# A change to a kernel

A Trainium2 kernel in raw Bass. Each change is traced through the code before it is run; then its result is given, and at the end why.

## The inputs

From the reference program:

~~~python
D_MODEL = 1024
BATCH = 1
SEQ = 1024
DEPTH = 2
DEC_BATCH = 8
DEC_SEQ = 8
PAST_LEN = 256
PAGE_SIZE = 128
MI_HEADS = 4
MI_DQK = 64
MI_DV = 128
MI_CHUNK = 64
GD_HEADS = 4
GD_DK = 128
GD_DV = 128
GD_CONV = 4
GD_CHUNK = 64
NSA_HEADS = 8
NSA_KV_HEADS = 2
HEAD_DIM = 64
CMP_BLOCK = 32
CMP_STRIDE = CMP_BLOCK // 2
CMP_HIDDEN = 256
SEL_BLOCK = 64
SEL_TOPN = 16
WINDOW = 512
FORCE_SCORE = 1e4
FOX_HEADS = 8
Q_BLOCK = 128
N_BUCKETS = 32
MAX_DISTANCE = 128
D_FF = 4 * D_MODEL
EPS = 1e-6
NEG_BIG = -1e30
N_EVEN = (DEPTH + 1) // 2
N_ODD = DEPTH // 2
MI_QKW = MI_HEADS * MI_DQK
MI_VW = MI_HEADS * MI_DV
GD_KW = GD_HEADS * GD_DK
GD_VW = GD_HEADS * GD_DV
GD_CONV_CH = 2 * GD_KW + GD_VW
EVEN_SPLITS = (MI_QKW, MI_QKW, MI_VW, MI_VW, MI_HEADS, MI_HEADS,
               GD_KW, GD_KW, GD_VW, GD_VW, GD_HEADS, GD_HEADS)
EVEN_MIX = MI_VW + GD_VW
NSA_KVW = NSA_KV_HEADS * HEAD_DIM
ODD_MIX = (NSA_HEADS + FOX_HEADS) * HEAD_DIM
kernel_name = 'hybrid_mlstm_gdn_nsa_fox_step'
~~~

The reference program's inputs, by name, type and shape:

~~~text
x_prompt: float32 [1, 1024, 1024]
x_sample: float32 [8, 8, 1024]
state_mlstm_c: float32 [1, 8, 4, 64, 128]
state_mlstm_n: float32 [1, 8, 4, 64]
state_mlstm_m: float32 [1, 8, 4]
state_gdn_s: float32 [1, 8, 4, 128, 128]
state_gdn_conv: float32 [1, 8, 3, 1536]
cache_nsa_kv: float32 [1, 20, 128, 4, 2, 64]
state_nsa_win: float32 [1, 8, 256, 2, 2, 64]
cache_fox_kv: float32 [1, 20, 128, 2, 8, 64]
cache_fox_logf: float32 [1, 20, 128, 8]
page_table: int32 [8, 2]
norm_mix: float32 [2, 1024]
norm_mlp: float32 [2, 1024]
norm_final: float32 [1024]
w_up: float32 [2, 1024, 4096]
w_down: float32 [2, 4096, 1024]
w_in_even: float32 [1, 1024, 3600]
w_out_even: float32 [1, 1024, 1024]
mi_b_i: float32 [1, 4]
mi_b_f: float32 [1, 4]
mi_norm: float32 [1, 512]
gd_conv_w: float32 [1, 4, 1536]
gd_a_log: float32 [1, 4]
gd_dt_bias: float32 [1, 4]
gd_norm: float32 [1, 128]
w_in_odd: float32 [1, 1024, 2848]
w_out_odd: float32 [1, 1024, 1024]
nsa_cmp_pos: float32 [1, 2, 32, 64]
nsa_cmp_w1: float32 [1, 2, 2048, 256]
nsa_cmp_w2: float32 [1, 2, 256, 64]
fox_b_f: float32 [1, 8]
rel_bias: float32 [32, 8]
~~~

## The kernel

This version passes the check below. Parts that the changes do not touch are left out, as marked.

~~~python
from contextlib import ExitStack, contextmanager
import numpy as np
import concourse.bass as bass
from concourse import mybir
F32 = mybir.dt.float32
F32R = mybir.dt.float32r
I32 = mybir.dt.int32
ALU = mybir.AluOpType
ACT = mybir.ActivationFunctionType
AX = mybir.AxisListType.X
P = 128
DM = 1024
KT = DM // P
NPROMPT = 1024
NB, NT = 8, 8
NS = NB * NT
TOK = NPROMPT + NS
CH = 364
TP = 3 * CH
NC = NPROMPT // P
# ... lines 21 to 27 left out
H = 8
# ... lines 29 to 31 left out
        self.sem, self.values, self.count, self.first = handle, values, 0, not values
# ... lines 33 to 38 left out
    def at(self, name):
        return 1 if self.first else self.values[name]
# ... lines 41 to 76 left out
def bank(ps, n):
    return ps[:, 512 * n:512 * (n + 1)]
# ... lines 79 to 84 left out
    return bass.AP(tensor=ROUNDED[ap.tensor.name], offset=ap.offset, ap=ap.ap)
HALVES = ((1, 0), (0, 1), (0, 0))
def keep_busy(pe, to, ident, n):
    for _ in range(n):
        pe.matmul(to[:, 0:P], ident[:], ident[:], start=True, stop=True)
# ... lines 90 to 101 left out
def stream(pr, name, ps, W, tiles, following=None, arrive=(), leave=(), norm=None, store=None, halves=(), first=False, ahead=None, stores=()):
# ... lines 103 to 105 left out
    with pr.stage(name, steps=["pe", "act", "dve"], sems=["w0", "w1", "high", "split", "arrive", "leave", "stored", "raw0", "raw1"] + (FIRST if following else []),
                  inherited=[sem for sem, _ in stores]) as (block, s):
        pe_, act_, dve_ = s["pe"], s["act"], s["dve"]
# ... lines 109 to 112 left out
        def need(e, who, name):
            e.wait_ge(on[who].sem, on[who].at(name))
# ... lines 115 to 229 left out
        def _(act):
# ... lines 231 to 238 left out
            if norm:
                if norm["total"] is not None:
                    need(act, "dve", "mean")
                    nc.scalar.activation(norm["r"], norm["r"], ACT.Sqrt).then_inc(act_.sem, act_.mark("root"))
                act.wait_ge(pe_.sem, pe_.at("spread"))
                nc.scalar.activation(norm["row"][:, 0:NPROMPT], row8, ACT.Copy).then_inc(act_.sem, act_.mark("row8"))
                nc.scalar.activation(norm["row"][:, NPROMPT:TP], row_end, ACT.Copy).then_inc(act_.sem, act_.mark("row"))
# ... lines 246 to 307 left out
def load_x(pr, I, xT, hn, plain, xin, junk, state, hist, wcol, gcols, rstd, C, ps, following):
    nc = pr.nc
    gcol, ident, gains = gcols[:, 0], C["ident"], state[0:40, 3072:3072 + P]
    hist_in, wrow = state[0:24, 0:1536], state[0:4, 1536:3072]
    with ExitStack() as c:
        with pr.stage("loadx", steps=["pe", "act", "dve", "pool"], sems=["x0", "x1", "x2", "x3", "pad", "state", "ident", "gains", "ones"] + FIRST) as (block, s):
# ... lines 314 to 316 left out
            def turned(i, j):
                return bank(ps, 2 * (i % 4) + j).rearrange("p (k t) -> p k t", k=4)[:, :, 0:token_rows(i)]
            @block.sync
            def _(sp):
                for i in range(NC + 1):
                    if i >= 4:
                        sp.wait_ge(pe_.sem, pe_.at(("turned", i - 4)))
# ... lines 324 to 334 left out
                    if i == 4:
                        sp.dma_start(hist_in, I["state_gdn_conv"][0].rearrange("b j c -> (b j) c")).then_inc(s["state"], 16)
                        sp.dma_start(wrow, I["gd_conv_w"][0]).then_inc(s["state"], 16)
                        first_load(sp, s, *following)
            @block.tensor
            def _(pe):
                for i in range(NC + 1):
# ... lines 342 to 353 left out
                    t.then_inc(pe_.sem, pe_.mark(("turned", i)))
# ... lines 355 to 357 left out
                pe.wait_ge(s["state"], 32)
# ... lines 359 to 366 left out
                t.then_inc(pe_.sem, pe_.mark("state"))
# ... lines 368 to 401 left out
            def _(dve):
# ... lines 403 to 416 left out
                for i in range(NC + 1):
                    r = token_rows(i)
                    dve.wait_ge(pe_.sem, pe_.at(("turned", i)))
                    for j in (0, 1):
                        g = gcol[:, 4 * j:4 * j + 4].unsqueeze(2).to_broadcast([P, 4, r])
                        step(("scaled", i, j), V.tensor_tensor(xT[:, 4 * j:4 * j + 4, P * i:P * i + r], turned(i, j), g, ALU.mult))
                    step(("plain", i), V.tensor_copy(plain[:, 4:8, P * i:P * i + r], turned(i, 1)))
# ... lines 424 to 428 left out
                dve.wait_ge(pe_.sem, pe_.at("state"))
# ... lines 430 to 433 left out
def mlstm(pr, I, O, C, Z, GC, RT, G, gam, blocks, bufs, ps):
# ... lines 435 to 438 left out
    Cs, Cb = room([P, 2, 2, 129]), room([P, NB, 2, 129])
# ... lines 440 to 447 left out
    batches = (slice(0, 5), slice(5, 7), slice(7, 9))
# ... lines 449 to 457 left out
    def cols(i):
        return slice(P * i, P * i + token_rows(i))
    def wide(i):
        return slice(P * i, P * i + (P if i < NC else TP - NPROMPT))
    def hp(h):
        return slice(64 * (h % 2), 64 * (h % 2) + 64)
# ... lines 464 to 471 left out
    with pr.stage("mlstm", steps=["pe", "act", "dve", "pool"], sems=["sel", "sel0", "masks", "later", "state", "blocks", "gam", "gate", "st"]) as (block, s):
        pe_, act_, dve_, pool_ = s["pe"], s["act"], s["dve"], s["pool"]
        @block.sync
        def _(sp):
# ... lines 476 to 491 stand in the diff
            for n in ("level", "block32"):
                sp.dma_start(C[n][:], I["c_" + n]).then_inc(s["later"], 16)
            sp.dma_start(C["sel"][:, 8:16], I["c_sel"][:, 8:16]).then_inc(s["later"], 16)
            sp.wait_ge(dve_.sem, dve_.at(("Cb", NB - 1)))
            for x in range(2):
                sl = slice(64 * x, 64 * x + 64)
                for b in range(NB):
                    sp.dma_start(O["s_mlstm_c"][0, b].rearrange("(y x) d v -> x d y v", x=2)[x], Cb[sl, b, :, 0:P]).then_inc(s["st"], 16)
                for y in range(2):
                    sp.dma_start(O["s_mlstm_n"][0, :, 2 * y + x, :].rearrange("b (d o) -> d b o", o=1), Cb[sl, :, y, P:P + 1],
                                 allow_slow_non_contiguous=True).then_inc(s["st"], 16)
            sp.wait_ge(dve_.sem, dve_.at(("C", NC - 1)))
            for x in range(2):
                sl = slice(64 * x, 64 * x + 64)
                sp.dma_start(O["p_mlstm_c"][0, 0].rearrange("(y x) d v -> x d y v", x=2)[x], Cs[sl, NC % 2, :, 0:P]).then_inc(s["st"], 16)
                sp.dma_start(O["p_mlstm_n"][0, 0].rearrange("(y x) (d o) -> x d y o", x=2, o=1)[x], Cs[sl, NC % 2, :, P:P + 1],
                             allow_slow_non_contiguous=True).then_inc(s["st"], 16)
# ... lines 509 to 511 left out
        def _(pe):
            def need(st, name):
                pe.wait_ge(st.sem, st.at(name))
# ... lines 515 to 519 left out
            keep_busy(pe, bank(ps, 4), C["ident"], 15)
# ... lines 521 to 550 left out
            def read_out(i):
# ... lines 552 to 557 left out
                else:
                    need(dve_, "cols")
                    need(dve_, "ends")
                    pe.wait_ge(s["state"], 16 * 6)
# ... lines 562 to 590 left out
            def turn_back(k):
# ... lines 592 to 594 left out
                if not k:
                    need(dve_, ("Cb", NB - 1))
# ... lines 597 to 626 left out
            keep_busy(pe, bank(ps, 0), C["ident"], 16)
            for k in (7, 8):
                turn_back(k)
            keep_busy(pe, bank(ps, 0), C["ident"], 14)
        @block.scalar
        def _(act):
            A = nc.scalar
            def need(st, name):
                act.wait_ge(st.sem, st.at(name))
# ... lines 636 to 668 left out
                step(("gate", h), A.activation(gate[:, h], gate[:, h], ACT.Copy, scale=gam[:, h:h + 1]))
            def high(k):
                i = order[k]
# ... lines 672 to 677 stand in the diff
            for i in range(NC):
                if i + 1 < NC:
                    prepare(i + 1)
# ... lines 681 to 697 left out
        def _(pool):
            E = nc.gpsimd
            def need(st, name):
                pool.wait_ge(st.sem, st.at(name))
# ... lines 702 to 705 left out
            pool.wait_ge(s["blocks"], 16)
            for y in (0, 1):
                step("qm" if y else "qm0", E.tensor_tensor(qm[:, y], qas[:, y].rearrange("p (o t) -> p o t", o=1).broadcast_to([P, NB, NS]),
                                                           blocks.rearrange("p (b t) -> p b t", b=NB), ALU.mult))
# ... lines 710 to 721 left out
        def _(dve):
# ... lines 723 to 725 left out
            def need(st, name):
                dve.wait_ge(st.sem, st.at(name))
# ... lines 728 to 761 left out
            def state(i):
                need(pe_, ("CU", i))
                if i == 0:
                    step(("C", i), V.tensor_copy(Cs[:, 1], CU))
# ... lines 766 to 769 left out
                    step(("C", i) if y else ("C0", i), V.scalar_tensor_tensor(out=Cs[:, (i + 1) % 2, y], in0=Cs[:, i % 2, y], scalar=ends[:, y, i:i + 1],
                                                                             in1=CU[:, y], op0=ALU.mult, op1=ALU.add))
# ... lines 772 to 774 left out
                    step(("Cb", b) if y else ("Cb0", b), V.scalar_tensor_tensor(out=Cb[:, b, y], in0=Cb[:, b, y], scalar=ends[:, y, 8 + b:9 + b],
                                                                                in1=CUb[:, y], op0=ALU.mult, op1=ALU.add))
# ... lines 777 to 863 left out
def deltanet(pr, I, O, C, Z, GC, RT, beta_rows, G, gam, W, following, bufs, ps):
# ... lines 865 to 870 left out
    Sb = Arena(bufs[2])([P, NB * 4, P])
    mt, at = long([P, NC, 4, P]), long([P, NC, 4, P])
    rings, blocks, sample = long([P, 4 * 512]), long([P, 3 * 1024]), long([P, 2560])
# ... lines 874 to 876 left out
    S, kd = (t[:, 0:1024].rearrange("p (a h t) -> p a h t", a=2, h=4) for t in sample2)
# ... lines 878 to 880 left out
    gate, turned = (flat_slots[:, 1024 * n:1024 * n + 1024].rearrange("p (a h t) -> p a h t", a=2, h=4) for n in (1, 3))
# ... lines 882 to 917 left out
    def cols(i):
        return slice(P * i, P * i + token_rows(i))
    def wide(i):
        return slice(P * i, P * i + (P if i < NC else TP - NPROMPT))
# ... lines 922 to 925 left out
    def own_columns(h, u):
        t = rings if h % 2 else blocks
        return bass.AP(tensor=t.tensor, offset=t.offset + NS * u, ap=[t.ap[0], [P + NT, NB], [1, NT]])
# ... lines 929 to 940 left out
    with pr.stage("delta", steps=["pe", "act", "dve", "pool"], sems=["state", "beta", "low", "lower", "inverse"] + [f"x{i}" for i in range(NC)] + ["out", "last", "gate0", "gate1"] + FIRST) as (block, s):
        pe_, act_, dve_, pool_ = s["pe"], s["act"], s["dve"], s["pool"]
        @block.sync
        def _(sp):
# ... lines 945 to 947 left out
            sp.dma_start(Sb, I["state_gdn_s"][0].rearrange("b h k v -> k (b h) v")).then_inc(s["state"], 16)
            def blocks_out(i):
                sp.wait_ge(dve_.sem, dve_.at(("mt", i)))
                for b in range(4):
                    w = slice(32 * b, 32 * b + 32)
# ... lines 953 to 974 left out
                blocks_out(i)
            blocks_in(1)
# ... lines 977 to 983 stand in the diff
                if k == 3:
                    inverse_out(1)
# ... lines 986 to 989 left out
                if k == NC:
                    sp.wait_ge(dve_.sem, dve_.at(("S", NC - 1)))
                    sp.dma_start(O["p_gdn_s"][0, 0].rearrange("h k v -> k h v"), S[:, NC % 2]).then_inc(s["last"], 16)
# ... lines 993 to 996 left out
        def _(pe):
            def need(st, name):
                pe.wait_ge(st.sem, st.at(name))
            def done(mm_, name):
                mm_.then_inc(pe_.sem, pe_.mark(name))
            def prepare(i):
                r, cc, k = token_rows(i), cols(i), order.index(i)
                if k:
                    if k == 1:
                        keep_busy(pe, bank(ps, 7), C["ident"], 5)
# ... lines 1007 to 1011 left out
                if k:
                    if k == 1:
                        keep_busy(pe, bank(ps, 7), C["ident"], 5)
# ... lines 1015 to 1046 left out
            def sample_rest():
                pe.wait_ge(s["state"], 16)
                keep_busy(pe, bank(ps, 7), C["ident"], 7)
                for h in hs:
                    need(act_, ("masked", h))
                    for b in range(NB):
                        m = pe.matmul(VOs[:, h], masked[h % 2][:, b], Sb[:, 4 * b + h], start=(h == 0 and b == 0), stop=False, skip_group_check=True)
# ... lines 1054 to 1086 left out
            def second(i):
                if i == 0:
                    need(dve_, ("Sb", 2))
                    keep_busy(pe, bank(ps, 5), C["ident"], 9)
# ... lines 1091 to 1108 left out
            def fourth(i):
                need(dve_, ("xt", i, 1))
                if i == 0:
                    need(dve_, ("Sb", NB - 1))
# ... lines 1113 to 1116 left out
            def new_values(i):
                for h in hs:
                    m = pe.matmul(VN[:, h], xt[:, i % 2, h], Z[:, 16 + h, cols(i)], start=(h == 0), stop=not i, skip_group_check=True)
                if i:
                    need(act_, ("nwt", i))
                    need(dve_, ("S", i - 1))
                    for h in hs:
                        m = pe.matmul(VN[:, h], nwt[:, h], S[:, i % 2, h], start=False, stop=True, skip_group_check=True)
                done(m, ("vn", i))
            def turn_back(k):
# ... lines 1127 to 1130 left out
                if k + 1 < NC:
                    need(dve_, ("S", k + 1))
                for h in hs:
                    m = pe.transpose(HT[k][:, h, 0:r], turned[0:r, k % 2, h, :], C["ident"][0:r, 0:r])
                done(m, ("HT", k))
            need(dve_, ("Sb", 0))
            need(dve_, ("D", NC - 1))
            need(act_, ("eg", NC - 1))
            keep_busy(pe, bank(ps, 0), C["ident"], 13)
# ... lines 1140 to 1143 left out
            for i in range(NC):
                more = i + 1 < NC
                new_values(i)
                if more:
# ... lines 1148 to 1155 stand in the diff
                    m = pe.matmul(SU[:, h], kd[:, i % 2, h], vn[:, h], start=True, stop=True)
                done(m, ("SU", i))
                if more:
# ... lines 1159 to 1162 left out
                for h in hs:
                    m = pe.matmul(to[:, h], at[:, i, h], vn[:, h], start=True, stop=not i)
                    if i:
                        m = pe.matmul(to[:, h], Z[:, 8 + h, cols(i)], S[:, i % 2, h], start=False, stop=True)
                    if h == 1 and more:
                        third(i + 1)
                done(m, ("O", i))
# ... lines 1170 to 1177 stand in the diff
            def need(st, name):
                act.wait_ge(st.sem, st.at(name))
            def step(name, ins):
# ... lines 1181 to 1278 left out
            def need(st, name):
                pool.wait_ge(st.sem, st.at(name))
# ... lines 1281 to 1339 left out
        def _(dve):
# ... lines 1341 to 1343 left out
            def need(st, name):
                dve.wait_ge(st.sem, st.at(name))
# ... lines 1346 to 1368 left out
                step(("at", i), V_.tensor_tensor(A, QKT[0:r, :, 0:r], D[:, :, 0:r], ALU.mult))
# ... lines 1370 to 1377 left out
            def eliminate(g, first_t, end):
                for t in range(first_t, end, -1):
                    c = t // 2
                    w = 16 - c
                    part = tmp[:, 0:t * w].rearrange("p (s t) -> p s t", t=w)
                    need(dve_, ("row", g, t + 1))
                    step(("part", g, t), V_.tensor_tensor(part, U[g][:, 0:t, t:t + 1].broadcast_to([P, t, w]), V[g][:, t:t + 1, c:16].broadcast_to([P, t, w]), ALU.mult))
                    need(dve_, ("part", g, t))
                    step(("row", g, t), V_.tensor_tensor(V[g][:, 0:t, c:16], V[g][:, 0:t, c:16], part, ALU.subtract))
            def turn_inverse(g):
                need(dve_, ("row", g, 1))
                step(("VT", g), V_.tensor_copy(VT[g], V[g].rearrange("p s t -> p t s")))
# ... lines 1390 to 1402 left out
            eliminate(0, 27, 0)
            turn_inverse(0)
            def new_state(b):
                e = NT * b + NT - 1
                need(pe_, ("SUb", b))
                for h in hs:
                    ins = V_.scalar_tensor_tensor(out=Sb[:, 4 * b + h, :], in0=Sb[:, 4 * b + h, :], scalar=egs[:, h, e:e + 1],
                                                  in1=SUs[b][:, h, :], op0=ALU.mult, op1=ALU.add)
                step(("Sb", b), ins)
            for b in range(4):
                new_state(b)
            strengths(1)
            eliminate(1, 31, 29)
# ... lines 1416 to 1422 left out
            def to_t1(i, l):
                need(pe_, ("t1", i, l))
                step(("t1", i, l), V_.tensor_tensor(t1, T1, spread(GC[:, i, 64:68], P), ALU.mult))
            def to_xt(i, l):
                need(pe_, ("xt", i, l))
                step(("xt", i, l), V_.tensor_tensor(xt[:, i % 2], xt[:, i % 2], XT, ALU.subtract))
            def to_x(i):
                need(pe_, ("x", i))
                step(("x5", i), V_.tensor_tensor(x[:, i % 2], x[:, i % 2], X, ALU.subtract))
            def scaled(k):
# ... lines 1433 to 1441 left out
                step(("hs", k), V_.tensor_tensor(turned[0:r, k % 2], result(k)[0:r], spread(fac[0:r, k], P), ALU.mult))
            def gated(k):
# ... lines 1444 to 1446 left out
                r = token_rows(i)
                step(("z", k), V_.scalar_tensor_tensor(out=Z[:, 16:20, cols(i)], in0=HT[k][:, :, 0:r], scalar=gam[:, 4:5], in1=gate[:, k % 2, :, 0:r],
# ... lines 1449 to 1463 stand in the diff
                    to_t1(i + 1, 0)
                need(pe_, ("SU", i))
                if i == 0:
                    step(("S", i), V_.tensor_copy(S[:, 1], SU))
                else:
                    for h in hs:
                        ins = V_.scalar_tensor_tensor(out=S[:, (i + 1) % 2, h], in0=S[:, i % 2, h], scalar=elast[:, i, h:h + 1],
                                                      in1=SU[:, h], op0=ALU.mult, op1=ALU.add)
# ... lines 1472 to 1498 stand in the diff
                gated(k)
def layer0_products(pr, I, O, C, hn, low, Z, zg, GC, RT, row, rstd, W, conv_state, gate_tile, G, beta_rows, saved, room, ps):
# ... lines 1501 to 1507 left out
    quarter = [slice(32 * q, 32 * q + 4) for q in range(4)]
# ... lines 1509 to 1532 left out
    with pr.stage("products", steps=["pe", "act", "dve", "pool"],
                  sems=["w0", "w1", "high", "split", "small", "keep", "saved", "beta", "st", "G0", "G1", "unit_rows"] + [f"unit{j}" for j in range(8)]) as (block, s):
        pe_, act_, dve_, pool_ = s["pe"], s["act"], s["dve"], s["pool"]
        sets = [ps[:, 1536 * k:1536 * (k + 1)].rearrange("p (c n) -> p c n", n=512)[:, :, 0:CH] for k in (0, 1)]
        view = {("product", g): sets[g % 2] for g in range(total)}
        row8, row_end, unit_sums, turned = ps[:, 3072:4096], bank(ps, 2)[:, CH:CH + TP - NPROMPT], bank(ps, 6)[:, 0:CH], bank(ps, 7)
# ... lines 1539 to 1541 left out
        def _(sp):
            sp.wait_ge(pool_.sem, pool_.at("gate_zero"))
            for q, c0 in enumerate([1536, 1540, 3592, 3596]):
                sp.dma_start(raw[:, 1, :, 32 * q:32 * q + 4], w[:, c0:c0 + 4].rearrange("(k p) m -> p k m", p=P),
                             allow_slow_non_contiguous=True).then_inc(s["w1"], 16)
# ... lines 1547 to 1555 left out
            sp.dma_start(m0, I["state_mlstm_m"][0].rearrange("b h -> h b"), allow_slow_non_contiguous=True).then_inc(s["small"], 16)
# ... lines 1557 to 1560 left out
            def unit_spread(j):
                sp.dma_start(spread_in[j], bass.AP(tensor=unit_rows.tensor, offset=TP * j, ap=[[0, P], [1, TP]])).then_inc(s[f"unit{j}"], 16)
            for g in range(3, total):
# ... lines 1564 to 1581 left out
                if g == 12:
                    sp.wait_ge(dve_.sem, dve_.at("m_out"))
                    sp.dma_start(O["p_mlstm_m"].rearrange("a b h -> (b h) a"), mout[:, 0:1]).then_inc(s["st"], 16)
                    sp.dma_start(O["s_mlstm_m"][0].rearrange("b h -> h b"), mout[:, 1:1 + NB], allow_slow_non_contiguous=True).then_inc(s["st"], 16)
# ... lines 1586 to 1620 left out
            def need(st, name):
                pe.wait_ge(st.sem, st.at(name))
# ... lines 1623 to 1685 left out
            def need(st, name):
                act.wait_ge(st.sem, st.at(name))
# ... lines 1688 to 1738 left out
            def need(st, name):
                dve.wait_ge(st.sem, st.at(name))
# ... lines 1741 to 1771 left out
                step("sp", V.scalar_tensor_tensor(out=R["g"], in0=R["g"], scalar=0.0, in1=R["t2"], op0=ALU.max, op1=ALU.add))
# ... lines 1773 to 1915 left out
def mlp_fourteen(pr, I, layer, ps, W, wslots, rawn, hid, xT, x, u, row, gx, norm, ending, saved=None):
# ... lines 1917 to 2000 left out
    with pr.stage(f"mlp{layer}", steps=["pe", "act", "dve", "pool"],
                  sems=["second", "w0", "w1"] + stores + [f"op{m}{b}" for m in order for b in (0, 1)] + [f"stored{y}" for y in range(8)]) as (block_, s_):
        pe_, act_, dve_, pool_ = s_["pe"], s_["act"], s_["dve"], s_["pool"]
        @block_.sync
        def _(sp):
            def need(st, name):
                sp.wait_ge(st.sem, st.at(name))
# ... lines 2008 to 2085 left out
        def _(pe):
            def need(st, name):
                pe.wait_ge(st.sem, st.at(name))
# ... lines 2089 to 2094 left out
            for i in range(NC + 1):
                m = pe.matmul(sums[0:width[i], i:i + 1], norm["total"][:, P * i:P * i + width[i]], W["ones"][:, 0:1], start=True, stop=True)
            done(m, "sums")
            def plain(k, t):
                return slice(TP * k + hw * t, TP * k + hw * t + hw)
# ... lines 2100 to 2112 left out
            for i in range(NC + 1):
                dst = row8[:, P * i:P * i + P] if i < NC else row_end[:, 0:NS]
                m = pe.matmul(dst, W["ones"][0:width[i]], norm["diag"][0:width[i], i, 0:width[i]], start=True, stop=True)
# ... lines 2116 to 2163 left out
                    done(mm, ("N", d, m, i))
            for s, m in jobs:
                if s < G:
# ... lines 2167 to 2173 stand in the diff
                st_wait(pe_, ("plain", 0) if j < 2 else ("plain", 1, 0))
                return
            s, m = jobs[j - 4]
# ... lines 2177 to 2181 left out
        def _(act):
            A = nc.scalar
            def need(st, name):
                act.wait_ge(st.sem, st.at(name))
# ... lines 2186 to 2211 left out
            def squared(n, t):
                c = slice(hw * t, hw * t + hw)
                need(dve_, ("final", n, t))
                step(("squared", n, t), A.activation(square_of(n, t), xT[:, n, c], ACT.Square))
            def scaled(n, t):
                c = slice(hw * t, hw * t + hw)
# ... lines 2218 to 2228 left out
            step("root", A.activation(norm["r"], norm["r"], ACT.Sqrt))
# ... lines 2230 to 2232 left out
            for i in range(NC + 1):
                ins = A.activation(norm["diag"][:, i, :], norm["ident"][:], ACT.Copy, scale=norm["r"][:, i:i + 1])
# ... lines 2235 to 2238 left out
            step("row8", A.activation(norm["row"][:, 0:NPROMPT], row8, ACT.Copy))
            step("row", A.activation(norm["row"][:, NPROMPT:TP], row_end, ACT.Copy))
# ... lines 2241 to 2271 left out
            def need(st, name):
                pool.wait_ge(st.sem, st.at(name))
# ... lines 2274 to 2322 left out
            def need(st, name):
                dve.wait_ge(st.sem, st.at(name))
# ... lines 2325 to 2514 left out
def panel_load(sp, sem, panel, n, x):
    c0, m = PANELS[n]
    rows = panel["w"][512 * x:512 * (x + 1)].rearrange("(k p) m -> p k m", p=P)
    if n == 1:
        sp.dma_start(panel["raw"][:, x, :, 0:280], rows[:, :, c0:c0 + 280]).then_inc(sem, 16)
        sp.dma_start(panel["raw"][:, x, :, 280:288], rows[:, :, FF0:FF0 + 8], allow_slow_non_contiguous=True).then_inc(sem, 16)
    else:
        sp.dma_start(panel["raw"][:, x], rows[:, :, c0:c0 + m]).then_inc(sem, 16)
def panel_split(nc, pool, sem, done, panel, n, x):
    blocks = 3 if n == 1 else 4
# ... lines 2525 to 2533 left out
def token_major(pr, I, O, W, xs, panel, total, rstd, stage_buf, gates, ones, ahead, stored, gx, ident, ps):
    nc = pr.nc
    units = [(n, i) for n in range(4) for i in range(NC + 1)]
    NSL = 4
    with pr.stage("tokmajor", steps=["pe", "act", "dve"],
                  sems=["w0", "w1", "first0", "first1", "first2", "first3", "halves", "hist", "rowvalid", "pages", "ahead_raw", "ahead_high", "ahead_low"]) as (block, s):
        pe_, act_, dve_ = s["pe"], s["act"], s["dve"]
# ... lines 2541 to 2703 left out
def tables(pr, I, O, C, W, T, mix, foxsel, w1, arena, ps):
# ... lines 2705 to 2707 left out
    NU, NSL, UNITS = 12, 4, 384
    X = [arena([P, 8, UNITS + 2]) for _ in range(2)]
    windows, tin = arena([P, H, 256]), arena([P, NSL, 2, 256])
# ... lines 2711 to 2723 left out
    with pr.stage("tables", steps=["pe", "act", "dve"],
                  sems=["w", "bf", "pages", "gs", "st", "new", "ld", "byd", "windows", "bydT", "windowsT", "rows", "foxsel", "ahead"] + [f"t{k}" for k in range(NSL)]) as (block, s):
        pe_, act_, dve_ = s["pe"], s["act"], s["dve"]
        @block.sync
        def _(sp):
            def need(st, name):
                sp.wait_ge(st.sem, st.at(name))
            def tokens(u):
# ... lines 2732 to 2738 left out
                for g in range(2):
                    page = sp.value_load(W["pages"][0:1, 2 * (u - 4) + g:2 * (u - 4) + g + 1], min_val=0, max_val=NPOOL - 1)
                    src = I["cache_nsa_kv"][0, bass.ds(page, 1), :, 0:2].rearrange("o (q w) a g d -> q w (o a g d)", w=2)
                    sp.dma_start(tin[64 * g:64 * g + 64, u % NSL], src).then_inc(st, 16)
            sp.dma_start(bf, bass.AP(tensor=I["fox_b_f"].tensor, offset=0, ap=[[0, P], [1, 8]])).then_inc(s["bf"], 16)
# ... lines 2744 to 2753 left out
            sp.dma_start(windows, bass.AP(tensor=byd.tensor, offset=0, ap=[[1, P], [3 * P, H], [1, 256]])).then_inc(s["windows"], 16)
            sp.wait_ge(s["bydT"], 16)
            sp.dma_start(windowsT, bass.AP(tensor=bydT.tensor, offset=1, ap=[[1, P], [3 * P, H], [1, 256]])).then_inc(s["windowsT"], 16)
            for u in range(5, NU):
                tokens(u)
            for b in range(NB):
                for g in range(2):
                    page = sp.value_load(W["pages"][0:1, 2 * b + g:2 * b + g + 1], min_val=0, max_val=NPOOL - 1)
                    sp.dma_start(L[:, g, b, :], I["cache_fox_logf"][0, bass.ds(page, 1)].rearrange("o t h -> t (o h)")).then_inc(s["pages"], 16)
            sp.wait_ge(s["st"], 16)
            for b in range(NB):
                sp.dma_start(FN[NT * b:NT * (b + 1), PAST:TK], O["s_fox_logf"][0, b].rearrange("t h -> h t"),
                             allow_slow_non_contiguous=True).then_inc(s["new"], 16)
            for h in range(H):
                sp.dma_start(gS[NT * h:NT * (h + 1)], W["gates"].rearrange("(b t) (h c) -> h t b c", t=NT, c=3)[h],
                             allow_slow_non_contiguous=True).then_inc(s["gs"], 16)
# ... lines 2770 to 2782 left out
        def _(pe):
            def need(st, name):
                pe.wait_ge(st.sem, st.at(name))
            def done(m, name):
                m.then_inc(pe_.sem, pe_.mark(name))
            def turned(u):
                pe.wait_ge(s[f"t{u % NSL}"], landed[u])
                if u >= 2:
                    need(act_, ("X", u - 2))
                for n in range(4):
                    for w in range(2):
                        m = pe.matmul(bank(ps, u % 2)[64 * w:64 * w + 64, P * n:P * (n + 1)], tin[:, u % NSL, w, 64 * n:64 * n + 64], C["ident"][:], start=True, stop=True)
                done(m, ("X", u))
# ... lines 2796 to 2805 left out
            def distances():
# ... lines 2807 to 2811 left out
                    c0 = 97 - 16 * (n - 9)
                    m = pe.matmul(bank(ps, 7)[:, 8 * n:8 * n + 8], oh[:, c0:c0 + P], relx, start=True, stop=True)
                done(m, "c")
            def near(q):
                if q == 0:
                    pe.wait_ge(s["windows"], 16)
                    need(dve_, "F")
                    need(dve_, "byd")
                done(pe.matmul(bank(ps, 2 + q), turn, windows[:, 2 * q:2 * q + 2, :].rearrange("p h n -> p (h n)"), start=True, stop=True), ("near", q))
            def blocks_turned():
                need(dve_, "Bc")
                need(dve_, "bydT")
                for h in range(H):
                    m = pe.transpose(bank(ps, 6 + h // 4)[0:16, P * (h % 4):P * (h % 4 + 1)], Bc[:, h, :], C["ident"][:])
                done(m, "BcT")
            def near_up(q):
                if q == 0:
# ... lines 2829 to 2841 stand in the diff
            turned(4)
            turned(5)
# ... lines 2844 to 2846 left out
            for u in range(6, NU):
                if u >= NU - 3:
                    keep_busy(pe, bank(ps, 7), C["ident"], 4)
                turned(u)
            keep_busy(pe, bank(ps, 7), C["ident"], 4)
# ... lines 2852 to 2878 left out
        def _(act):
            A = nc.scalar
            def need(st, name):
                act.wait_ge(st.sem, st.at(name))
# ... lines 2883 to 2886 left out
            for kv in range(2):
                for x in range(2):
                    act.dma_start(w2[kv][:, :, 64 * x:64 * x + 64], I["nsa_cmp_w2"][0, kv].rearrange("(m q) d -> q m d", q=P)).then_inc(s["w"], 16)
                for x in range(2):
                    act.dma_start(X[kv][:, :, UNITS + x:UNITS + x + 1], I["nsa_cmp_pos"][0, kv].rearrange("(x a w o) d -> x (w d) a o", x=2, w=2, o=1)[x],
                                  allow_slow_non_contiguous=True).then_inc(s["w"], 16)
# ... lines 2893 to 2918 left out
            def need(st, name):
                dve.wait_ge(st.sem, st.at(name))
# ... lines 2921 to 3000 left out
def fox_attention(pr, I, O, C, W, T, mix, two, rest, ps):
# ... lines 3002 to 3046 left out
    with pr.stage("fox", steps=["pe", "act", "dve", "pool"], sems=["v0", "v1", "ahead", "copy0", "copy1", "row0", "row1"]) as (block, s):
        pe_, act_, dve_, pool_ = s["pe"], s["act"], s["dve"], s["pool"]
        MISC = bank(ps, 7)
        def S(n):
            return bank(ps, n % 3)
# ... lines 3052 to 3108 left out
        def _(pe):
            def need(st, name):
                pe.wait_ge(st.sem, st.at(name))
            def scores(n):
# ... lines 3113 to 3115 left out
                cols = slice(512 * q + c, 512 * q + 512)
                keys = slice(P * kt, P * (kt + 1))
# ... lines 3118 to 3123 left out
                pe.matmul(S(n)[:, c:512], r32(piece(x, KA)[:, keys]), r32(piece(x, QA)[:, cols]), start=True, stop=False)
                diagonal = kt >= 4 * q
                mm = pe.matmul(S(n)[:, c:512], r32(piece(x, KB)[:, keys]), r32(piece(x, QB)[:, cols]), start=False, stop=not diagonal)
                if diagonal:
                    mm = pe.matmul(S(n)[:, c:c + P], r32(MK[:, 0, :]), r32(MK[:, 2, :]), start=False, stop=True)
# ... lines 3129 to 3148 left out
                pe.transpose(MISC[0:4, 0:P], nm[:, h % 2, 4 * q:4 * q + 4], C["ident"][:]).then_inc(pe_.sem, pe_.mark(("nr", h, q)))
# ... lines 3150 to 3163 left out
            def blend(j, q):
                need(dve_, ("out", units.index((2 * j + 1, q))))
                for v in turned[:1]:
# ... lines 3167 to 3172 left out
            mixed, turned = [], []
            for x in (0, 1):
                for j in range(4):
                    for i in range(4 * x, 4 * x + 4):
                        t = pe.transpose(ps[:, 1024 * j + P * i:1024 * j + P * (i + 1)], tk[:, i, P * j:P * (j + 1)], C["ident"][:])
                    t.then_inc(pe_.sem, pe_.mark(("kf", j, x)))
# ... lines 3179 to 3185 stand in the diff
                maxima(m)
            turn(0, 0)
            turned.insert(0, (0, 0))
# ... lines 3189 to 3194 stand in the diff
                if n + 2 < N:
                    scores(n + 2)
                if n < N:
                    for m in at_step[n]:
                        maxima(m)
                for v, t in turn_step.items():
                    if t == n:
                        turn(*v)
                        turned.insert(0, v)
# ... lines 3204 to 3209 left out
        def _(act):
            def need(st, name):
                act.wait_ge(st.sem, st.at(name))
# ... lines 3213 to 3233 left out
            for n in range(N + 1):
                if n < N:
# ... lines 3236 to 3240 left out
                    nc.scalar.activation(prob[:, n % 3, c:512], S(n)[:, c:512], ACT.Exp).then_inc(act_.sem, act_.mark(("exp", n)))
# ... lines 3242 to 3284 left out
            def need(st, name):
                dve.wait_ge(st.sem, st.at(name))
# ... lines 3287 to 3352 left out
def nsa_attention(pr, I, O, C, W, T, mix, wflat, two, rest, ps):
# ... lines 3354 to 3412 left out
    with pr.stage("nsa", steps=["pe", "act", "dve", "pool"],
                  sems=["v", "far", "qs1", "qs2", "vc", "sample", "copy_k0", "copy_k1", "copy0", "copy1", "copy2", "row0", "row1", "row2"]) as (block, s):
        pe_, act_, dve_, pool_ = s["pe"], s["act"], s["dve"], s["pool"]
        MISC = bank(ps, 7)
        def S(n):
            return bank(ps, n % 3)
# ... lines 3419 to 3473 left out
        def _(pe):
            def need(st, name):
                pe.wait_ge(st.sem, st.at(name))
# ... lines 3477 to 3524 left out
                pe.transpose(MISC[0:16, 0:P], nm[:, u % 2, :], C["ident"][:]).then_inc(pe_.sem, pe_.mark(("nr", u)))
# ... lines 3526 to 3549 left out
            mixed, turned = [], []
            for x, kind in enumerate(("sel", "win")):
                for i in range(NC):
                    t = pe.transpose(turned_keys(kind)[:, P * i:P * (i + 1)], rows[kind][:, i, :], C["ident"][:])
                t.then_inc(pe_.sem, pe_.mark(("turned", kind)))
# ... lines 3555 to 3585 left out
        def _(act):
            def need(st, name):
                act.wait_ge(st.sem, st.at(name))
# ... lines 3589 to 3625 left out
            for n in range(N + 1):
                if n < N:
# ... lines 3628 to 3636 left out
                    nc.scalar.activation(prob[0:r, n % 3, :], S(n)[0:r], ACT.Exp).then_inc(act_.sem, act_.mark(("exp", n)))
# ... lines 3638 to 3683 left out
            def need(st, name):
                dve.wait_ge(st.sem, st.at(name))
# ... lines 3686 to 3800 left out
def sample_load(sp, I, place, b, pages_, what, sem):
    foxs, pages, wins = place
    one, four = slice(P * what, P * (what + 1)), slice(512 * what, 512 * (what + 1))
    for g in range(2):
        sp.dma_start(pages[:, g, one], I["cache_nsa_kv"][0, bass.ds(pages_[g], 1), :, 2 + what].rearrange("o t g d -> t (o g d)")).then_inc(sem, 16)
        sp.dma_start(foxs[:, g, four], I["cache_fox_kv"][0, bass.ds(pages_[g], 1), :, what].rearrange("o t h d -> t (o h d)")).then_inc(sem, 16)
    sp.dma_start(wins[:, :, one], I["state_nsa_win"][0, b, :, what].rearrange("(g t) k d -> t g (k d)", t=P)).then_inc(sem, 16)
def sample_attention(pr, I, O, C, W, T, mix, wflat, following, arena, ps):
# ... lines 3809 to 3822 left out
    with pr.stage("sample", steps=["pe", "act", "dve", "pool"], sems=["k0", "k1", "k2", "k3", "v0", "v1", "v2", "v3",
                                                                       "new", "same", "mask"] + FIRST) as (block, s):
        pe_, act_, dve_, pool_ = s["pe"], s["act"], s["dve"], s["pool"]
        KT = [bank(ps, n).rearrange("p (x k) -> p x k", x=2) for n in (0, 1)]
        S = ps[:, 1024:2560].rearrange("p (k n) -> p k n", k=3)
# ... lines 3828 to 3834 left out
        def rows(y):
            return slice(NS * (y % 2), NS * (y % 2) + NS)
# ... lines 3837 to 3842 left out
        def _(sp):
# ... lines 3844 to 3865 left out
            sp.dma_start(same, I["c_blocksample"].rearrange("b n -> n b"), allow_slow_non_contiguous=True).then_inc(s["same"], 16)
# ... lines 3867 to 3871 left out
        def _(pe):
            def need(st, name):
                pe.wait_ge(st.sem, st.at(name))
# ... lines 3875 to 3879 left out
            def turn_keys(p, tiles):
                for t in tiles:
# ... lines 3882 to 3887 stand in the diff
                        need(turner[t + 4], ("kT", p - 1, t + 4))
                        if t == 1 and p >= 2:
# ... lines 3890 to 3894 left out
            def scores(p):
# ... lines 3896 to 3902 left out
                for k in range(2):
                    for y in (0, 1):
                        pe.matmul(S[rows(y), k, 0:TK], Qn[:, 2 * p + y, :], kT[:, y, k, :], start=True, stop=True)
                for y in (0, 1):
                    pe.matmul(Sc[rows(y)], Qn[:, 2 * p + y, :], kcS[:, 2 * p + y, :], start=True, stop=True)
                for j in range(4):
                    for y in (0, 1):
                        pe.matmul(S[rows(y), 2, 0:TK], Qf[:, j, 2 * p + y, :], kT[:, y, 2 + j, :], start=(j == 0), stop=False, skip_group_check=True)
                for y in (0, 1):
                    m = pe.matmul(S[rows(y), 2, 0:TK], C["foxsel"][:, 2 * p + y, :], FS[:], start=False, stop=True, skip_group_check=True)
# ... lines 3913 to 3948 left out
            keep_busy(pe, bank(ps, 2), C["ident"], 8)
# ... lines 3950 to 3956 left out
            for p in range(pairs):
                if p + 1 < pairs:
                    scores(p + 1)
# ... lines 3960 to 3965 stand in the diff
                m = pe.transpose(TURNED[:, k, :], pnew[:, k].rearrange("p b t -> p (b t)"), C["ident"][0:NS, 0:NS])
            done(m, "pnew")
            keep_busy(pe, bank(ps, 2), C["ident"], 8)
# ... lines 3969 to 3983 left out
            keep_busy(pe, bank(ps, 2), C["ident"], 5)
        @block.scalar
        def _(act):
            A = nc.scalar
            def need(st, name):
                act.wait_ge(st.sem, st.at(name))
# ... lines 3990 to 3996 left out
            def turned(p):
                need(pe_, ("turn0", p))
                if p:
                    need(pe_, ("pv", p - 1))
                step(("pT", p), A.activation(pT[:, 0:4, :], PT[0], ACT.Copy))
# ... lines 4002 to 4009 left out
            for p in range(pairs):
                if p:
                    turned(p - 1)
# ... lines 4013 to 4018 left out
                for k in range(4):
                    src = S[:, k, 0:TK] if k < 3 else Sc
# ... lines 4021 to 4025 left out
            turned(pairs - 1)
# ... lines 4027 to 4036 left out
            def need(st, name):
                pool.wait_ge(st.sem, st.at(name))
# ... lines 4039 to 4061 left out
        def _(dve):
# ... lines 4063 to 4065 left out
            def need(st, name):
                dve.wait_ge(st.sem, st.at(name))
# ... lines 4068 to 4095 left out
            def turned(p):
                need(pe_, ("turn", p))
                if p:
                    need(pe_, ("pv", p - 1))
                step(("pT", p), V.tensor_copy(pT[:, 4:7, :], PT[1]))
            for p in range(pairs):
# ... lines 4102 to 4105 left out
                v = S[:, 0:2, P:TK]
                step(("bias", p, 0), V.tensor_tensor(v, v, Bs2.rearrange("p (o k) -> p o k", o=1).broadcast_to([P, 2, P + NT]), ALU.add))
                v = S[:, 2, PAST:TK]
# ... lines 4109 to 4121 stand in the diff
                need(act_, ("exp", p))
                step(("rec", p), V.reciprocal(cf, rs))
                need(dve_, ("rec", p))
# ... lines 4125 to 4131 left out
            turned(pairs - 1)
# ... lines 4133 to 4144 left out
def layer1(pr, I, O, C, xT, hn, wslots, row, rstd, gx, ps):
# ... lines 4146 to 4148 left out
    with ExitStack() as c:
# ... lines 4150 to 4177 left out
        with ExitStack() as c2:
            w1 = c2.enter_context(nc.sbuf_tensor("cmp_w1", [P, 2, 16, 256], F32))
            with nc.sbuf_tensor("raw2", [P, 2, KT, P], F32) as raw:
                Wq = {"raw": raw, "half": [wslots[:, 0:2], wslots[:, 2:4]], "ones": C["ones"], "ident": C["ident"]}
                stream(pr, "queries", ps, Wq, tiles, ahead=ahead, stores=stores,
                       leave=[(w1[:, kv], I["nsa_cmp_w1"][0, kv].rearrange("(a q) m -> q a m", q=P)) for kv in range(2)],
                       norm=dict(total=None, r=rstd, diag=qflat[:, 6 * TP:6 * TP + (NC + 1) * P].rearrange("p (i n) -> p i n", n=P), row=row[:], lows=[], ident=C["ident"]))
# ... lines 4185 to 4197 left out
        pe_, act_, dve_ = s["pe"], s["act"], s["dve"]
# ... lines 4199 to 4315 left out
def program(nc, I, O, values):
    pr = Program(nc, values)
    with ExitStack() as c:
        xT = two_ways(nc, c, "xT", [P, KT, TP])
        C = {}
        for n in ("ident", "ones"):
            C[n] = c.enter_context(nc.sbuf_tensor("sb_" + n, list(I["c_" + n].shape), F32))
        ps = c.enter_context(nc.psum_tensor("ps", [P, 8 * 512], F32))
        row = two_ways(nc, c, "row", [P, TP])
        rstd = c.enter_context(nc.sbuf_tensor("rstd", [P, NC + 1], F32))[:]
# ... lines 4326 to 4386 left out
~~~

## The check

Each version is built for the chip and then run in the instruction-level simulator with its race detector on. The run must end, and the outputs must be finite and agree with the reference within bounds. A version can fail by a data race, a semaphore race, a deadlock, NaN or inf, wrong values, a read of memory that it has not written, or a refusal by the build. The simulator fills memory that was never written with NaN and refuses most reads of bytes that still belong to an earlier tile. The race detector takes semaphore waits and drains, with what follows from them, as order. Queue order serves between TensorE's matmuls and transposes, except in the row-tile case below; on another engine it does not order a compute instruction's write after an earlier compute instruction's read, whatever the distance. It also counts as data races, when nothing orders them, two engines on one PSUM bank and 32-partition quadrant, reads included; two matmuls from different row tiles of one tiling mode into one bank and quadrant; and two Pool instructions in which different Q7 cores both read or both write the same 16 partitions, the cores being counted from each operand's start partition. A wait on an engine's compute instruction covers its earlier compute instructions. Most reads of SBUF or PSUM bytes last written under another tensor's name are refused, padding included.

## Change 1, to the kernel above

~~~diff
--- before.py
+++ after.py
@@ -476,16 +476,11 @@
             sp.dma_start(C["sel"][:, 4:8, 0:64], I["c_sel"][:, 4:8, 0:64]).then_inc(s["sel"], 16)
             for n in ("maskS", "maskP"):
                 sp.dma_start(C[n][:], I["c_" + n]).then_inc(s["masks"], 16)
-            sp.dma_start(blocks, bass.AP(tensor=I["c_blocksample"].tensor, offset=0, ap=[[0, P], [1, NB * NS]])).then_inc(s["blocks"], 16)
-            for x in range(2):
-                sl = slice(64 * x, 64 * x + 64)
-                for y in range(2):
-                    sp.dma_start(Cb[sl, :, y, P:P + 1], I["state_mlstm_n"][0, :, 2 * y + x, :].rearrange("b (d o) -> d b o", o=1),
-                                 allow_slow_non_contiguous=True).then_inc(s["state"], 16)
             for x in range(2):
                 sl = slice(64 * x, 64 * x + 64)
                 sp.dma_start(Cb[sl].rearrange("p b y v -> p (b y) v")[:, :, 0:P], I["state_mlstm_c"][0].rearrange("b (y x) d v -> x d (b y) v", x=2)[x]) \
                     .then_inc(s["state"], 16)
+            sp.dma_start(blocks, bass.AP(tensor=I["c_blocksample"].tensor, offset=0, ap=[[0, P], [1, NB * NS]])).then_inc(s["blocks"], 16)
             sp.dma_start(gam[:, 0:4], I["mi_norm"][0].rearrange("(h v) -> v h", v=P), allow_slow_non_contiguous=True).then_inc(s["gam"], 16)
             sp.dma_start(gam[:, 4:5], I["gd_norm"].rearrange("a v -> v a")).then_inc(s["gam"], 16)
             sp.dma_start(gate, G[0:4].rearrange("h p t -> p h t")).then_inc(s["gate"], 16)
@@ -672,6 +667,11 @@
                 need(dve_, ("z", k))
                 step(("high", k), A.activation(r32(Z[:, 0:4, wide(i)]), Z[:, 4:8, wide(i)], ACT.Copy))
             act.dma_start(C["sel"][:, 0:4], I["c_sel"][:, 0:4]).then_inc(s["sel0"], 16)
+            for x in range(2):
+                sl = slice(64 * x, 64 * x + 64)
+                for y in range(2):
+                    act.dma_start(Cb[sl, :, y, P:P + 1], I["state_mlstm_n"][0, :, 2 * y + x, :].rearrange("b (d o) -> d b o", o=1),
+                                  allow_slow_non_contiguous=True).then_inc(s["state"], 16)
             prepare(NC)
             prepare(0)
             squares(NC)
@@ -977,7 +977,7 @@
             inverse_out(0)
             sp.wait_ge(pe_.sem, pe_.at(("t1s", 2)))
             inverse_in(0)
-            sp.wait_ge(dve_.sem, dve_.at(("Sb", NB - 1)))
+            sp.wait_ge(dve_.sem, dve_.at(("Sb", 6)))
             sp.dma_start(O["s_gdn_s"][0].rearrange("b h k v -> k (b h) v"), Sb).then_inc(s["out"], 16)
             sp.wait_ge(s["out"], 16)
             for k in range(NC + 1):
@@ -1148,8 +1148,7 @@
                     first(i + 1)
                 need(act_, ("vn", i))
                 need(pool_, ("kd", i))
-                if i:
-                    need(dve_, ("S", i - 1))
+                need(dve_, ("S", i - 1) if i else ("Sb", 6))
                 if i >= 2:
                     need(dve_, ("z", i - 2))
                 for h in hs:
@@ -1170,8 +1169,10 @@
                 if more:
                     fourth(i + 1)
             for k in range(NC - 2, NC + 1):
+                if k == NC - 1:
+                    keep_busy(pe, bank(ps, 6), C["ident"], 7)
                 turn_back(k)
-            keep_busy(pe, bank(ps, 6), C["ident"], 14)
+            keep_busy(pe, bank(ps, 6), C["ident"], 18)
         @block.scalar
         def _(act):
             A = nc.scalar
@@ -1449,15 +1450,14 @@
                                                        op0=ALU.mult, op1=ALU.mult))
             to_t1(0, 0)
             new_state(4)
+            to_x(0)
+            to_xt(0, 0)
+            new_state(7)
+            to_t1(0, 1)
             new_state(5)
-            to_x(0)
-            eliminate(1, 29, 28)
-            to_xt(0, 0)
-            to_t1(0, 1)
+            to_xt(0, 1)
             new_state(6)
-            to_xt(0, 1)
-            new_state(7)
-            eliminate(1, 28, 24)
+            eliminate(1, 29, 25)
             for i in range(NC):
                 more = i + 1 < NC
                 if more:
@@ -1472,27 +1472,31 @@
                     step(("S", i), ins)
                 if more:
                     if i == 0:
-                        eliminate(1, 24, 21)
+                        eliminate(1, 25, 24)
                     if i == 1:
-                        eliminate(1, 15, 13)
+                        eliminate(1, 16, 14)
+                    if i == 2:
+                        eliminate(1, 5, 3)
                     to_x(i + 1)
                     to_xt(i + 1, 0)
-                    if i == 0:
-                        eliminate(1, 21, 20)
-                    if i == 1:
-                        eliminate(1, 13, 12)
+                    if i < 2:
+                        eliminate(1, 24 - 10 * i, 23 - 10 * i)
+                    if i == 2:
+                        eliminate(1, 3, 2)
                     to_t1(i + 1, 1)
-                    if i == 1:
-                        eliminate(1, 12, 11)
+                    if i < 2:
+                        eliminate(1, 23 - 10 * i, 22 - 10 * i)
+                    if i == 2:
+                        eliminate(1, 2, 0)
+                        turn_inverse(1)
                     to_xt(i + 1, 1)
                 if i == 0:
-                    eliminate(1, 20, 15)
+                    eliminate(1, 22, 16)
                 if 1 <= i < NC - 1:
                     gated(i - 1)
                 scaled(i)
                 if i == 1:
-                    eliminate(1, 11, 0)
-                    turn_inverse(1)
+                    eliminate(1, 12, 5)
             gated(NC - 2)
             scaled(NC)
             for k in (NC - 1, NC):
@@ -2167,7 +2171,7 @@
                     up(s, m)
                 else:
                     downward(s - G, m)
-            keep_busy(pe, bank(ps, 4), norm["ident"], 24 if layer == 0 else 8)
+            keep_busy(pe, bank(ps, 4), norm["ident"], 24)
         def freed(st_wait, job):
             j = at_job[job]
             if j < 4:
@@ -2829,13 +2833,14 @@
                     pe.wait_ge(s["windowsT"], 16)
                 need(dve_, ("B", q))
                 done(pe.matmul(bank(ps, 2 + q), turn, windowsT[:, 2 * q:2 * q + 2, :].rearrange("p h n -> p (h n)"), start=True, stop=True), ("up", q))
-            keep_busy(pe, bank(ps, 3), C["ident"], 14)
+            keep_busy(pe, bank(ps, 3), C["ident"], 20)
             turned(0)
             distances()
             turned(1)
             forget_rows()
             turned(2)
             turned(3)
+            keep_busy(pe, bank(ps, 3), C["ident"], 14)
             for q in range(4):
                 near(q)
             blocks_turned()
@@ -3179,7 +3184,7 @@
             for j in (1, 2, 3):
                 need(act_, ("kf", j))
                 need(dve_, ("kf", j))
-                keep_busy(pe, bank(ps, 2 * j), C["ident"], 4)
+                keep_busy(pe, bank(ps, 2 * j), C["ident"], 5)
             need(act_, "MK")
             need(dve_, ("pattern", 0, QM))
             for m in at_step[-1]:
@@ -3189,6 +3194,7 @@
             turn(0, 1)
             turned.insert(0, (0, 1))
             need(act_, ("kf", 0))
+            keep_busy(pe, S(2), C["ident"], 6)
             scores(0)
             scores(1)
             for n in range(N + 1):
@@ -3882,6 +3888,8 @@
                     y, n = t // 3, t % 3
                     if n == 0:
                         keys_there(2 * p + y)
+                    if (p, t) == (0, 2):
+                        keep_busy(pe, bank(ps, 2), C["ident"], 5)
                     if t >= 2:
                         need(turner[t - 2], ("kT", p, t - 2))
                     elif p:
@@ -3960,6 +3968,8 @@
                 turn_weights(p)
                 if p + 2 < pairs:
                     turn_keys(p + 2, range(6))
+                else:
+                    keep_busy(pe, bank(ps, 0), C["ident"], 5)
                 values(p)
             need(pool_, ("pnew", pairs - 1))
             for k in range(3):
@@ -4109,13 +4119,13 @@
                 step(("bias", p, 2), V.tensor_tensor(v, v, mask2, ALU.add))
                 v = Sc[:, 7:15]
                 step(("bias", p, 3), V.tensor_tensor(v, v, Bcs2, ALU.add))
+                if p:
+                    turned(p - 1)
                 need(dve_, ("bias", p, 3))
                 if p:
                     need(act_, ("exp", p - 1))
                 step(("max0", p), V.tensor_reduce(nmx[:, 0:3], S[:, :, 0:TK], AX, ALU.max, negate=True))
                 step(("max", p), V.tensor_reduce(nmx[:, 3:4], Sc, AX, ALU.max, negate=True))
-                if p:
-                    turned(p - 1)
                 if p + 1 < pairs:
                     for t in (1, 2, 3):
                         keep(p + 1, t)
~~~

### Trace

1. Inventory, in diff order.
- mlstm sync: the `blocks` load moves after the two big `Cb` loads; four narrow `Cb[..., P:P+1]` loads leave this queue (sems `state`, `blocks`).
- mlstm scalar: the same four loads are issued there, still `state` += 16.
- delta sync: the wait before the `Sb` store becomes `("Sb", 6)`.
- delta tensor: SU gets a `("Sb", 6)` wait at i = 0; `keep_busy` into bank 6 before `turn_back(7)`, and 14 becomes 18 at the end.
- delta vector: `new_state` order becomes 4, 7, 5, 6; `eliminate(1, ...)` is cut differently; `turn_inverse(1)` moves to i = 2.
- mlp: 24 fillers for both layers, bank 4.
- tables: 20 fillers instead of 14; 14 more into bank 3 before `near`.
- fox: 5 fillers instead of 4; 6 new ones into S(2).
- sample tensor: fillers into bank 2 at (p, t) = (0, 2) and into bank 0 at the last two p. Sample vector: `turned(p - 1)` goes before the maxima.

2. mlstm loads. Increments on `state`: 2 on sync, 4 on scalar, 6 × 16 = 96. The tensor engine waits `pe.wait_ge(s["state"], 16 * 6)`. Could a partial set meet it? Only the full 96 does, so two queues sharing the semaphore do no harm there. Other waits on it, if any, are left out. The narrow loads write column 128 and the big ones columns 0:128, so the destinations are disjoint. The source shapes are unchanged.

3. Does the move to scalar make a cycle? The four loads carry no wait of their own and precede `prepare(NC)`. Scalar is an HWDGE issuer in the Trainium skill's DMA page, and the transfers are plain copies with no cast. `blocks` keeps its single increment and Pool's wait of 16. Closed by those counts.

4. delta, the store of `Sb`. Vector program order is now Sb 0, 1, 2, 3, 4, 7, 5, 6. A wait on Sb 6 covers the earlier vector instructions, so all eight batches are written when `sp.wait_ge(dve_.sem, dve_.at(("Sb", 6)))` passes. A wait left at Sb 7 would have exposed 5 and 6; the change accounts for that.

5. delta, the other wait. `fourth(0)` needs `("xt", 0, 1)` and `("Sb", NB - 1)`. Vector now runs Sb 4, x5, xt(0,0), Sb 7, t1(0,1), Sb 5, xt(0,1), Sb 6. Passing `fourth(0)` therefore implies 4, 7 and 5, but not 6. Who could overwrite `SUs[6]` early? SU at i = 0 is guarded by the added `need(dve_, ("S", i - 1) if i else ("Sb", 6))`. `fourth(0)`, `new_values(0)` and `first(1)` run before it. The bank assignment is in omitted lines, so it cannot be settled; no printed line puts SUs[6] under them.

6. Cycle check there. Vector waits for SUb 7 before handling batches 5 and 6. The SUb products come from the sample part, ahead of the printed `need(dve_, ("Sb", 0))`; whether SUb 7 waits on a later Sb is left out. `second(0)` needs Sb 2, and `fourth(0)` needs xt(0,1), which precedes Sb 6. Then SU waits for Sb 6, which needs only SUb 6. The printed edges have no cycle.

7. Elimination coverage. Before: 31..30, then onward from 29. After: (29,25) does 29 to 26. At i = 0, (25,24), (24,23), (23,22), (22,16). At i = 1, (16,14), (14,13), (13,12), (12,5). At i = 2, (5,3), (3,2), (2,0). Each row 31 to 1 occurs once, in order. `24 - 10 * i` gives 24 and 14, `23 - 10 * i` gives 23 and 13, and the ends 23/13 and 22/12 join up. Each step's `need(dve_, ("row", g, t + 1))` exists and also orders reuse of `tmp`.

8. Late `turn_inverse(1)`. Sync calls `inverse_out(1)` at k = 3. Vector reaches the turn at i = 2, before `gated(1)`. Trips k = 0, 1, 2 of sync precede it, so gates 0 to 2 do not depend on it. At i = 2 vector needs chunk 3's products before the turn, so a cycle arises only if chunk 3 uses group 1's inverse. That consumer is not printed. The k = 3 placement fits a use from chunk 4, which the tensor engine starts at i = 3. No failure follows from printed lines.

9. Bank 6 filler at k = 7. It runs after `turn_back(6)`, whose `need(dve_, ("S", k + 1))` covers S 7. Vector may still be in `scaled(7)` or `scaled(8)`, reading `result(k)`. Is a result in bank 6? The old filler came after all the turn_backs, so it proves nothing. The map is omitted; this stays an open risk.

10. mlp and first tables filler. They only lengthen writes into the same bank at the same place. `norm["ident"]` is used by scalar in the same function, so the operand exists.

11. Second tables filler: bank 3, between `turned(3)` and `near(0)`. `near(1)` writes bank 2 + 1 = 3. The waits in `near(0)` are windows, F and byd, and F is not an operand of that product. F may therefore guard a bank in 2 to 5, and the filler runs ahead of that wait. If `forget_rows` left its result in bank 3, a data race follows. `turned` uses banks 0 and 1, `distances` banks 5, 6 and 7; the bank of `forget_rows` is left out. This is the sharpest open question.

12. fox. Transposes for j = 1 fill banks 2 and 3, and the loop has already waited for kf 1 on both scalar and vector before its own filler into bank 2. S(2) is that same bank 2, so those readers are done. `scores(2)` comes later on the same engine, and queue order serves between these TensorE writes.

13. sample, tensor side. Bank 2 at (0, 2) precedes `scores(0)`, the first printed writer of S, so no reader of S exists yet. Bank 0 at p = 2 and 3 with four pairs: the last `turn_keys(3)` ran at p = 1, and `scores(3)` runs earlier in trip p = 2 using kT of pair 3. The evacuation must therefore be done, though its exact need is omitted.

14. sample, vector side. `turned(p - 1)` needs turn p - 1 and pv p - 2. The tensor order is scores(p), turn_weights(p - 1), turn_keys(p + 1), values(p - 1). turn_weights(p - 1) precedes the turn_keys that want this trip's `keep`, and rec(p - 1) came in the earlier trip. It does not need max(p). No cycle; `need(dve_, ("bias", p, 3))` still precedes the reductions.

15. Weighing. Waits, counts and row coverage agree wherever printed. The remaining faults would be PSUM data races: bank 3 in tables first in suspicion, then bank 6 and SUs[6] in delta; all depend on omitted bank maps. The riskiest access with a printed guard is the SU product at i = 0, closed by `else ("Sb", 6)`. The forecast is a pass, with a data race as the main alternative.

Verdict before the run: it passes the check (chance of passing: 60 in 100).

### Result

The version failed with a data race.

~~~text
PsumBankConflict: PSUM bank conflict (core 0): PE WRITE(ps) and the earlier DVE READ(ps) both use PSUM bank 3, partitions 0-31, and nothing orders them: the earlier instruction is DVE instruction #1313 and engine PE is only synchronized with DVE instructions through #1311.
Prior Instruction I-20705 : DVE TensorScalarPtr wait:S[tables_dve]>=2 out=[dt.float32@F_set:[[1024, 8], [1, 1024]]] in=[dt.float32@more_set+1540:[[4600, 8], [1, 1024]], 0, dt.float32@ps_set+1024:[[4096, 8], [1, 1024]]] op0=AluOpType.mult reverse0=False op1=AluOpType.add reverse1=False apply_transpose=False is_tensor_scalar_addr=False is_scalar_tensor_tensor=True is_tensor_tensor_scan=True negate_second_output=False  update:S[tables_dve]++1
Current Instruction I-20373 :  PE Matmult out=[dt.float32@ps_set+1536:[[4096, 128], [1, 128]]] in=[dt.float32@sb_ident_set:[[128, 128], [1, 128]], dt.float32@sb_ident_set:[[128, 128], [1, 128]]] start_tensor_calc=True stop_tensor_calc=True tile_size=(128, 128) tile_position=(0, 0) 
~~~

## Trying a fix

Step 11 found this fault. `ps_set+1024` with 1024 columns covers banks 2 and 3; the scan, DVE #1313, still reads it when PE, synchronized through #1311, writes the filler at `ps_set+1536`, bank 3. The filler belongs behind the waits of `near(0)`, which already serve `near(1)`.

~~~diff
--- before.py
+++ after.py
@@ -2822,4 +2822,5 @@
                     need(dve_, "F")
                     need(dve_, "byd")
+                    keep_busy(pe, bank(ps, 3), C["ident"], 14)
                 done(pe.matmul(bank(ps, 2 + q), turn, windows[:, 2 * q:2 * q + 2, :].rearrange("p h n -> p (h n)"), start=True, stop=True), ("near", q))
             def blocks_turned():
@@ -2841,5 +2842,4 @@
             turned(2)
             turned(3)
-            keep_busy(pe, bank(ps, 3), C["ident"], 14)
             for q in range(4):
                 near(q)
~~~

`near(1)` writes bank 3 with no wait beyond those of `near(0)`, and that passed before the change. The 14 fillers now stand behind the same waits, and TensorE queue order places `near(1)` after them. No wait is added, so no cycle arises. The remaining risk is a fault that this one hid: the new fillers in fox or sample, whose bank readers are partly left out. Chance of passing: 86 in 100.

The patched version passed the check.

The pass confirms that the waits of `near(0)` order the filler after the reader. The patch cures the fault but orders more than needed: the filler, which reads only `ident`, now also follows the `windows` wait and gives up filling that wait. The cause's "still reads it" overstates: the message says only that "nothing orders them". Which wait covers the scan stays unprinted. The patched version was not run on a chip.

## Why change 1 failed

PSUM is guarded by bank and 32-partition quadrant, reads included, so a filler whose product nobody uses needs the same order as a real write. Before the change, `need(dve_, "F")` likely gave it.

The Trainium skill's PSUM page says that such accesses at the same time raise `PSUM_COLLISION`, and colliding reads mostly get wrong data. A filler that ran first would overwrite columns still to be read.

The trace in hindsight. Step 11 found the place: "F may therefore guard a bank in 2 to 5, and the filler runs ahead of that wait." Step 15 put it first in suspicion and still forecast a pass.

It gave too little weight to what the printed code showed. `near(0)` waits for `"F"`, which its product does not use, so the wait most plausibly protects PSUM. `near(1)` writes bank 3 with no wait of its own, and `turned(2)` and `turned(3)` wait for no DVE instruction. A DVE read of bank 3 that no left-out wait before `turned(2)` covers would therefore rely on the waits of `near(0)`, and the filler passed none of them.

Step 11 put the possible writer at `forget_rows`. The message names the reader and the filler, not the instruction that wrote what the scan reads, so that stays likely.

The further risks of steps 5 and 9, `SUs[6]` and the bank 6 filler, stand unchanged in the patched version, so the check found no fault there. The counts in steps 2, 7 and 13 hold on recount.

To carry over. When a filler matmul is added into a PSUM bank, check that each access by another engine to the same bank and quadrants is ordered before or after it, and that it overwrites nothing still to be read. Where the readers are not in sight, look at the waits before the next real write to that bank. A wait for a value that the product does not read may be the one that guards the bank.
